# A change to a kernel

A Trainium2 kernel in raw Bass. Each change is traced through the code before it is run; then its result is given, and at the end why.

## The inputs

From the reference program:

~~~python
D_MODEL = 1024
BATCH = 1
SEQ = 512
DEPTH = 2
N_MIXERS = 2
HEAD_DIM = 64
V_DIM = 2 * HEAD_DIM
N_HEADS = D_MODEL // V_DIM
QK_WIDTH = N_HEADS * 2 * HEAD_DIM
V_WIDTH = N_HEADS * V_DIM
ROT_DIM = HEAD_DIM // 4
ROPE_THETA = 500000.0
Q_BLOCK = 128
CONV_WIDTH = 3
CONV_DIM = D_MODEL
D_FF = 4 * D_MODEL
EPS = 1e-6
N_ATTN = (DEPTH + 1) // 2
N_CONV = DEPTH // 2
N_A_LAYERS = DEPTH // 2
N_B_LAYERS = DEPTH - N_A_LAYERS
DN_ALPHA = (2 * DEPTH) ** 0.25
DN_BETA = (8 * DEPTH) ** -0.25
SSD_EXPAND = 2
SSD_D_INNER = SSD_EXPAND * D_MODEL
SSD_HEAD_DIM = 64
SSD_N_HEADS = SSD_D_INNER // SSD_HEAD_DIM
SSD_N_GROUPS = 8
SSD_HEADS_PER_GROUP = SSD_N_HEADS // SSD_N_GROUPS
SSD_D_STATE = 128
SSD_CONV = 4
SSD_CHUNK = 128
SSD_GN = SSD_N_GROUPS * SSD_D_STATE
SSD_CONV_DIM = SSD_D_INNER + 2 * SSD_GN
SSD_IN_DIM = 2 * SSD_D_INNER + 2 * SSD_GN + SSD_N_HEADS
SSD_DT_MIN = 0.001
SSD_DT_MAX = 0.1
MLA_N_HEADS = D_MODEL // 128
MLA_Q_RANK = 384
MLA_KV_RANK = 256
MLA_NOPE = 128
def setup_inputs(seed=0):
    out = dict(first_inputs(seed))
    for name, value in second_inputs(seed + 1).items():
        if name != "x":
            out[name + "_2"] = value
    return out
def setup_inputs(seed=0):
    import zlib
    import numpy as np
    out = dict(_drawn_inputs(seed))
    spreads = {}
    factors = {'attn_lambda_q2': 8.0,
     'norm_mlp_post': 3.092,
     'ssd_conv_b_2': 8.0,
     'ssd_D_2': 8.0,
     'ssd_norm_g_2': 8.0,
     'kv_norm_g_2': 8.0,
     'kv_up_k_2': 3.083,
     'q_down_proj_2': 2.676,
     'q_norm_g_2': 8.0,
     'q_up_proj_2': 2.731,
     'ffn_conv_b_2': 6.678}
    for name, (base, spread) in spreads.items():
        noise = np.random.default_rng([zlib.crc32(name.encode()), seed]).standard_normal(out[name].shape)
        drawn = base * np.exp(spread * noise) if base else spread * noise
        out[name] = __import__('jax').numpy.asarray(drawn.astype(out[name].dtype))
    for name, factor in factors.items():
        out[name] = (out[name] * factor).astype(out[name].dtype)
    return out
~~~

## The kernel

This version passes the check below. Parts that the changes do not touch are left out, as marked.

~~~python
import math
from contextlib import ExitStack, contextmanager
import numpy as np
import concourse.bass as bass
from concourse import mybir
F32 = mybir.dt.float32
F32R = mybir.dt.float32r
I32 = mybir.dt.int32
ACT = mybir.ActivationFunctionType
ALU = mybir.AluOpType
AX_X = mybir.AxisListType.X
P = 128
T = 512
TB = T // P
D = 1024
DT_ = D // P
# ... lines 17 to 23 left out
HALF_ROT = 8
# ... lines 25 to 36 left out
FFN_T = FFN // P
FFN_HALVES = (10, 12)
MLA_NOPE, MLA_ROPE = 128, 64
# ... lines 40 to 62 left out
class Stage:
    def __init__(self, name, iters, slabs, ring):
        self.name, self.iters, self.slabs, self.ring = name, iters, slabs, ring
        self.first = None
# ... lines 67 to 71 left out
class Slab:
    def __init__(self, slot, k, width, source, use, freed):
        self.slot, self.k, self.width, self.source, self.use, self.freed = slot, k, width, source, use, freed
def loop(eng, n, start=0):
    return range(start, n)
SECTIONS = ("attention", "mlp 0", "conv", "mlp 1", "ssd", "ffn 0", "mla", "ffn 1")
def program(nc, a, out, sections=SECTIONS):
# ... lines 79 to 83 left out
    xT = sb("xT", [P, DT_, T])
    acc = sb("acc", [P, DT_, T])
# ... lines 86 to 101 left out
    tmp = sb("tmp", [P, 6, T])
# ... lines 103 to 106 left out
    ps = ctx.enter_context(nc.psum_tensor("ps", [P, 8, T], F32))
# ... lines 108 to 112 left out
    stat4, rstd4, half4 = sm[:, 0:4], sm[:, 4:8], sm[:, 8:12]
# ... lines 114 to 120 left out
    half_mean, shift_left, shift_sq = (ln[:, 4 * k:4 * k + 4] for k in range(3))
    def new(name):
        return ctx.enter_context(nc.semaphore(name))
    class s:
# ... lines 125 to 130 left out
        shifted = new("shifted")
        ln_small = new("ln_small")
        pre_sq = new("pre_sq")
        pre_sum = new("pre_sum")
        pre_stat = new("pre_stat")
# ... lines 136 to 140 left out
        cross_bc = new("cross_bc")
        acc_sq = new("acc_sq")
        half_sum = new("half_sum")
        factor_done = new("factor_done")
# ... lines 145 to 155 left out
        x_new = new("x_new")
# ... lines 157 to 270 left out
    def v(name, j=0):
        if isinstance(j, int):
            return vec[:, V[name] + j:V[name] + j + 1]
        return vec[:, bass.ds(j + V[name], 1)]
# ... lines 275 to 296 left out
    for section in sections:
# ... lines 298 to 307 left out
        elif section.startswith("mlp"):
            layer = int(section[-1])
# ... lines 310 to 313 left out
        elif section.startswith("ffn"):
            layer = int(section[-1])
# ... lines 316 to 379 left out
    def load_slabs(sp, first, end, behind=None):
# ... lines 381 to 391 left out
    class Split:
        def __init__(self):
            self.hi_next = self.lo_next = 0
# ... lines 395 to 452 left out
    def tally(name, n):
        tallies[name] = tallies.get(name, 0) + n
        return tallies[name] - n
    class Dense:
        def __init__(self, st, xh, xl, parts, ready, kind, gather=None, from_parts=False, tail=0):
            self.gather, self.from_parts, self.tail = gather, from_parts, tail
            self.shift = gather == "sums"
            self.st, self.xh, self.xl, self.parts, self.ready, self.kind = st, xh, xl, parts, ready, kind
            self.tiles = len(st.slabs) // parts
            self.ring = 4 if tail else min(self.tiles, 4)
            self.bank = 4 if parts > 1 or (self.tiles > 4 and not tail) else 0
            self.full = DT_ - tail
            self.before = acc_before[0]
            acc_before[0] += self.full
            if self.shift:
                self.f0, self.sh0 = next_tally("gathered"), tally("shifted", DT_)
                self.v0 = {x: tally(x, n) for x, n in (("cross_stat", 3), ("cross_var", 3), ("cross_bc", 5))}
                self.sum_bank = 3 if parts > 1 else 7
            self.g0 = tally("sq_sum", self.full + 1 + 2 * tail) if gather else 0
            self.sq0 = tally("acc_sq", self.full + 2 * tail) if gather else 0
# ... lines 473 to 509 left out
        def tensor(self, pe):
            st = self.st
            for n, i, t in self.order()[self.early:]:
# ... lines 513 to 515 left out
                for q in range(self.parts):
                    pos = t * self.parts + q
                    multiply(pe, st, pos, i, ps[:, self.bank_of(n), :], self.xh, self.xl, x0, first=q == 0,
                             last=q == self.parts - 1, ready=self.between(pe, n, x0), j0=self.rows.get(n, 0))
# ... lines 520 to 548 left out
        def shift_spread(self, pe):
# ... lines 550 to 553 left out
            end.then_inc(s.cross_bc, 1)
        def shift_mean(self, dve):
# ... lines 556 to 558 left out
            dve.wait_ge(s.cross_bc, self.v0["cross_bc"] + 1)
        def shifts(self):
            return (2, 3, 4, 5, 0, 1, 6, 7) if self.ahead else (2, 0, 1, 3, 4, 5, 6, 7)
        def shift_tile(self, dve, n):
            shift = ps[:, self.sum_bank, :]
# ... lines 564 to 568 left out
        def wait_shift(self, eng, n):
            eng.wait_ge(s.shifted, self.sh0 + self.shifts().index(n) + 1)
# ... lines 571 to 657 left out
        def evict(self, dve, n, po, cols=slice(0, T)):
# ... lines 659 to 666 left out
        def vector(self, dve):
# ... lines 668 to 672 left out
            for j, i, t in self.order():
# ... lines 674 to 683 left out
                if self.gather:
                    dve.wait_ge(s.acc_sq, j + (self.sq0 + 1))
                    src = tmp[:, 4 + j % 2, :]
                    dve.wait_ge(s.sq_sum, j + (SEED + self.g0 + 1))
                    dve.tensor_tensor(gather, gather, src, ALU.add).then_inc(s.sq_sum, 1)
# ... lines 689 to 692 left out
        def done(self, eng, j):
            eng.wait_ge(s.acc_done, SEED + self.before + j + 1)
    tiles_before = [0]
    hidden_before = [0]
    class Up:
        def __init__(self, st, h, norm):
            self.norm = norm
            self.st, self.h, self.tiles = st, h, 4
            self.before = tiles_before[0]
            tiles_before[0] += self.tiles * st.iters
            self.hid = hidden_before[0]
            hidden_before[0] += self.tiles * st.iters
            self.sq = squares_before[0]
            squares_before[0] += self.tiles * st.iters
# ... lines 707 to 718 left out
        def scalar(self, act):
            for i in loop(act, self.st.iters):
                for t in range(4):
# ... lines 722 to 728 left out
                    act.activation(tile(bh, 4 * i + t), tmp[:, 2 + t % 2, :], ACT.Copy).then_inc(s.hid_hi, 1)
        def vector(self, dve):
            for i in loop(dve, self.st.iters):
                for t in range(4):
# ... lines 733 to 736 left out
                    dve.tensor_tensor(tile(bl, 4 * i + t), tmp[:, 2 + t % 2, :],
                                      tile(bh, 4 * i + t).bitcast(F32), ALU.subtract).then_inc(s.hid_lo, 1)
# ... lines 739 to 749 left out
    def half_columns(half):
        return slice(half * T // 2, (half + 1) * T // 2)
    class Reduction:
# ... lines 753 to 755 left out
        def __init__(self, n, width, eps, bank, bank_in=7, squares=None):
            self.bank_in = bank_in
            self.n, self.scale, self.eps, self.bank = n, 1.0 / width, eps, bank
            self.r, self.s0, self.p = Reduction.count, Reduction.stats, Reduction.pows
            self.q0 = Reduction.sq
            Reduction.count += 1
            Reduction.stats += n
            Reduction.pows += 1
            Reduction.sq += squares or n
        sq = 0
        def square(self, act, j, src, to):
            act.wait_ge(s.stat_used, SEED + self.s0 + j - 1)
            act.activation(tmp[:, to, :], src, ACT.Square).then_inc(s.stat_in, 1)
        def stat(self, pe, j):
            pe.wait_ge(s.stat_in, self.q0 + j + 1)
            src = tmp[:, 4 + j % 2, :]
# ... lines 772 to 779 left out
        def gpsimd(self, pool):
            pool.wait_ge(s.var_done, self.r + 1)
            pool.tensor_tensor(rstd4, stat4, half4, ALU.pow).then_inc(s.rstd_done, 1)
        def ready(self, eng):
            eng.wait_ge(s.bc_done, self.r + 1)
    class Deferred:
        def __init__(self, gain, layer):
            self.gain, self.layer = gain, layer
            self.h = tally("h", 2 * DT_)
            self.p0, self.a0 = tally("pre_sq", DT_), tally("pre_sum", DT_)
            self.s0 = tally("pre_stat", 1)
            self.f = tally("factor", 2)
        def square(self, act, j):
            if j > 1:
                act.wait_ge(s.pre_sum, self.a0 + j - 1)
            act.activation(tmp[:, 4 + j % 2, :], xT[:, j, :], ACT.Square).then_inc(s.pre_sq, 1)
        def add_up(self, pool, j):
            pool.wait_ge(s.pre_sq, self.p0 + j + 1)
            if j == 0:
                pool.tensor_copy(gather, tmp[:, 4, :]).then_inc(s.pre_sum, 1)
            else:
                pool.wait_ge(s.pre_sum, self.a0 + j)
                pool.tensor_tensor(gather, gather, tmp[:, 4 + j % 2, :], ALU.add).then_inc(s.pre_sum, 1)
        def stat(self, pe):
            pe.wait_ge(s.pre_sum, self.a0 + DT_)
# ... lines 805 to 807 left out
            end.then_inc(s.pre_stat, 1)
        def vector(self, dve):
            dve.wait_ge(s.pre_stat, self.s0 + 1)
            dve.tensor_scalar(r_two, ps[:, 7, 0:4], 1.0 / D, EPS, ALU.mult, ALU.add).then_inc(s.factor_done, 1)
            dve.wait_ge(s.factor_done, self.f + 1)
            dve.scalar_tensor_tensor(r_four, r_two, EPS, r_two, ALU.mult, ALU.mult).then_inc(s.factor_done, 1)
        def wait_factor(self, eng):
            eng.wait_ge(s.factor_done, self.f + 2)
        def ready(self, pe, k):
            pe.wait_ge(s.h_lo, self.h + k + 1)
    class DeferredSpread:
        def __init__(self, gain, layer):
            self.gain, self.layer = gain, layer
            self.red = Reduction(DT_ + 1, D, EPS, 7, bank_in=5, squares=DT_)
            self.h = tally("h", 2 * DT_)
        def ready(self, pe, k):
            pe.wait_ge(s.h_lo, self.h + k + 1)
    class Plain:
        gain = None
        def __init__(self):
            self.h = tally("h", 2 * DT_)
        def ready(self, pe, k):
            pe.wait_ge(s.h_lo, self.h + k + 1)
    class PreNorm:
        BANK = 4
        def __init__(self, gain, layer):
            self.gain, self.layer = gain, layer
            self.h = tally("h", DT_)
            self.g0, self.sq0 = tally("sq_sum", DT_ + 1), tally("acc_sq", DT_)
            self.v0 = {x: tally(x, 1) for x in ("cross_stat", "cross_var", "cross_rstd", "cross_bc")}
        def g(self, j):
            return v(self.gain, self.layer * DT_ + j)
        def scalar(self, act):
            split.hi(act, 1)
            act.wait_ge(s.vec_in, 16)
            for j in range(DT_):
                x_loaded(act, j)
                act.activation(hh[:, j, :], xT[:, j, :], ACT.Copy, scale=self.g(j)).then_inc(s.h_hi, 1)
                if j % 4 == 3:
                    split.hi(act, 2 + j // 4)
            for j in range(DT_):
                act.wait_ge(s.sq_sum, SEED + self.g0 + j)
                act.activation(ps[:, j % 2, :], xT[:, j, :], ACT.Square).then_inc(s.acc_sq, 1)
# ... lines 851 to 854 left out
        def vector(self, dve):
# ... lines 856 to 858 left out
            for j in range(DT_):
                dve.wait_ge(s.h_hi, self.h + j + 1)
                dve.scalar_tensor_tensor(hl[:, j, :], xT[:, j, :], self.g(j), hh[:, j, :].bitcast(F32), ALU.mult,
                                         ALU.subtract).then_inc(s.h_lo, 1)
# ... lines 863 to 876 left out
        def spread(self, pe):
# ... lines 878 to 880 left out
            end.then_inc(s.cross_bc, 1)
        def tables(self, dve):
            dve.wait_ge(s.cross_bc, self.v0["cross_bc"] + 1)
# ... lines 884 to 888 left out
        def gpsimd(self, pool):
            split.lo(pool, 3)
            pool.wait_ge(s.cross_var, self.v0["cross_var"] + 1)
            pool.tensor_tensor(rstd4, stat4, half4, ALU.pow).then_inc(s.cross_rstd, 1)
        def ready(self, pe, k):
            pe.wait_ge(s.h_lo, self.h + k + 1)
    class Crossing:
        STAT, SPREAD = (5, 9)
        def __init__(self, gain, layer, dense, then):
            self.gain, self.layer, self.dense, self.then = gain, layer, dense, then
            self.next = None
            d = dense
            self.tail = list(range(DT_ - d.tail, DT_))
            self.split_at = d.st.end
            if d.parts > 1:
                self.bank = {(0, 7): 7, (1, 7): 4}
                self.scratch = 6
            else:
                self.bank = {(0, 6): 4, (0, 7): 5, (1, 6): 6, (1, 7): 7}
                self.scratch = 4
            n = 2 * d.tail
            self.m0, self.e0 = tally("tail_mm", d.tail), tally("tail_acc", n)
# ... lines 911 to 916 stand in the diff
            d = self.dense
            st, cols = d.st, half_columns(half)
            for n in self.tail:
                i, t = n // d.tiles, n % d.tiles
                po = ps[:, self.bank[half, n], cols]
                self.bank_free(pe, half, n)
                x0 = 0
                for q in range(d.parts):
# ... lines 925 to 927 left out
                    for j in range(slab.k):
                        w = slice(j * slab.width, (j + 1) * slab.width)
                        end = product(pe, po, wh[:, slab.slot, w], wl[:, slab.slot, w], d.xh[:, x0 + j, cols],
                                      d.xl[:, x0 + j, cols], x0 + j == 0, q == d.parts - 1 and j == slab.k - 1)
# ... lines 932 to 938 left out
        def bank_free(self, pe, half, n):
# ... lines 940 to 942 left out
            if d.shift and d.parts == 1 and not d.ahead:
# ... lines 944 to 946 left out
        def head_products(self, pe, half):
            parts = self.next.head(pe)
            cols = half_columns(half)
# ... lines 950 to 967 left out
        def tensor(self, pe):
# ... lines 969 to 978 left out
            if not self.next:
# ... lines 980 to 991 left out
        def tail_square(self, act, half, n):
            bank, cols, k = self.bank[half, n], half_columns(half), self.number(half, n)
            act.wait_ge(s.tail_acc, self.e0 + k + 1)
            act.activation(ps[:, bank, cols], acc[:, n, cols], ACT.Square).then_inc(s.acc_sq, 1)
        def scalar(self, act):
            split.hi(act, self.split_at + self.ahead())
            for n in self.tail:
# ... lines 999 to 1011 stand in the diff
        def ahead(self):
            return self.next.ahead if self.next else 0
        def tail_out(self, dve, half, n):
            d, k = self.dense, self.number(half, n)
            if half == 0:
# ... lines 1017 to 1019 left out
            cols = half_columns(half)
            d.evict(dve, n, ps[:, self.bank[half, n], cols], cols).then_inc(s.tail_acc, 1)
        def tail_sum(self, dve, half, n):
            k, cols = self.number(half, n), half_columns(half)
            dve.wait_ge(s.acc_sq, self.q0 + k + 1)
            dve.wait_ge(s.sq_sum, self.a0 + k)
            room = self.squares[:, cols]
            dve.tensor_tensor(room, room, ps[:, self.bank[half, n], cols], ALU.add).then_inc(s.sq_sum, 1)
        def vector(self, dve):
            for n in self.tail:
                self.tail_out(dve, 0, n)
                self.tail_sum(dve, 0, n)
            self.variance(dve, 0)
            for j in range(self.early_firsts):
                self.first(dve, 0, j)
# ... lines 1035 to 1041 stand in the diff
                        self.first_low(dve)
# ... lines 1043 to 1049 stand in the diff
                        self.tail_out(dve, 1, DT_ - 1)
                    if half == 0 and j == total:
                        self.tail_sum(dve, 1, DT_ - 1)
                    if half == 0 and j == factor:
                        self.variance(dve, 1)
        early_firsts = 0
        def spread_mean(self, pe, half):
            pass
        def power(self, pool, half):
            b = slice(2 * half, 2 * half + 2)
            pool.wait_ge(s.cross_var, self.v1 + half + 1)
            pool.tensor_tensor(rstd4[:, b], stat4[:, b], half4[:, b], ALU.pow).then_inc(s.cross_rstd, 1)
        def low(self, eng, half, j):
            cols = half_columns(half)
            eng.wait_ge(s.h_hi, self.then.h + half * DT_ + j + 1)
            eng.tensor_tensor(hl[:, j, cols], self.source(j)[:, cols], hh[:, j, cols].bitcast(F32),
                              ALU.subtract).then_inc(s.h_lo, 1)
        def gpsimd(self, pool):
            if self.dense.ahead:
                split.lo(pool, self.split_at + self.ahead() - 1)
                self.power(pool, 0)
                split.lo(pool, self.split_at + self.ahead())
            else:
# ... lines 1073 to 1079 stand in the diff
                self.low(pool, 0, j)
                if j == 3:
                    self.power(pool, 1)
            split.lo(pool, self.split_at + self.ahead() + 1)
            for j in range(DT_):
                self.low(pool, 1, j)
            split.lo(pool, self.split_at + self.ahead() + self.next.more)
        def done(self, eng, j, half=1):
            eng.wait_ge(s.x_new, self.x + half * DT_ + j + 1)
    class SquareCrossing(Crossing):
        squares = gather
        def __init__(self, gain, layer, dense, then, factor=None):
            super().__init__(gain, layer, dense, then())
            self.factor = factor
            self.s1, self.v1, self.b1 = tally("cross_stat", 2), tally("cross_var", 2), tally("cross_bc", 2)
            self.n = tally("norm", 2 * DT_)
# ... lines 1096 to 1102 left out
        def spread(self, pe, half):
            bank = self.bank[half, DT_ - 1]
            pe.wait_ge(s.cross_rstd, self.r0 + half + 1)
            for b in (2 * half, 2 * half + 1):
                end = pe.transpose(ps[:, bank, b * P:(b + 1) * P], rstd4[:, b:b + 1].to_broadcast([P, P]), ident)
            end.then_inc(s.cross_bc, 1)
        def source(self, j):
            return acc[:, j, :] if self.then.gain else xT[:, j, :]
        def high(self, act, half, j):
            cols = half_columns(half)
            act.wait_ge(s.x_new, self.x + half * DT_ + j + 1)
            if self.then.gain:
                g = v(self.then.gain, self.then.layer * DT_ + j)
                if half == 0 and j == 0:
                    act.activation(hh[:, j, cols], xT[:, j, cols], ACT.Copy, scale=g).then_inc(s.h_hi, 1)
                    return
                act.activation(hh[:, j, cols], xT[:, j, cols], ACT.Copy, scale=g)
                act.activation(acc[:, j, cols], xT[:, j, cols], ACT.Copy, scale=g).then_inc(s.h_hi, 1)
            else:
                act.activation(hh[:, j, cols], xT[:, j, cols], ACT.Copy).then_inc(s.h_hi, 1)
        def first_value(self, dve):
            pass
        def first_low(self, dve):
# ... lines 1126 to 1128 left out
            cols = half_columns(0)
            dve.wait_ge(s.h_hi, self.then.h + 1)
            dve.scalar_tensor_tensor(hl[:, 0, cols], xT[:, 0, cols], v(self.then.gain, self.then.layer * DT_),
                                     hh[:, 0, cols].bitcast(F32), ALU.mult, ALU.subtract).then_inc(s.h_lo, 1)
        def variance(self, dve, half):
# ... lines 1134 to 1136 left out
            if self.factor:
                self.factor.wait_factor(dve)
# ... lines 1139 to 1142 left out
        def first(self, dve, half, j):
            cols = half_columns(half)
            if j == 0:
                dve.wait_ge(s.cross_bc, self.b1 + half + 1)
            room = ps[:, self.scratch, 256 * (j % 2):256 * (j % 2) + 256]
            dve.scalar_tensor_tensor(room, acc[:, j, cols], v(self.gain, self.layer * DT_ + j),
                                     ps[:, self.bank[half, DT_ - 1], cols], ALU.mult, ALU.mult).then_inc(s.normed, 1)
        def second(self, dve, half, j):
            cols, k = half_columns(half), half * DT_ + j
            room = ps[:, self.scratch, 256 * (j % 2):256 * (j % 2) + 256]
            dve.wait_ge(s.normed, self.n + k + 1)
            dve.tensor_tensor(xT[:, j, cols], xT[:, j, cols], room, ALU.add).then_inc(s.x_new, 1)
    class LayerCrossing(Crossing):
        squares = gather2
        def __init__(self, gain, bias, layer, dense, last=False):
            super().__init__(gain, layer, dense, None if last else Plain())
            self.bias = bias
            self.s1, self.v1, self.b1 = (dense.v0[x] + 1 for x in ("cross_stat", "cross_var", "cross_bc"))
            self.n, self.c0 = tally("norm", 2 * DT_), tally("shifted", 2 * DT_)
            self.l0 = tally("ln_small", 4)
            self.f1 = dense.f0 + dense.summed()
            if dense.ahead:
# ... lines 1165 to 1170 stand in the diff
                pe.wait_ge(s.shifted, self.dense.sh0 + DT_)
        def stat(self, pe, half):
            n0 = half * T // 2
            parts = [(gather, 0)] + [(acc[:, n, :], 0) for n in range(self.dense.summed(), DT_)] + [(gather2, 2)]
            pe.wait_ge(s.gathered, self.f1)
            if half and self.dense.parts == 1:
                pe.wait_ge(s.sq_sum, self.a0 + self.number(1, DT_ - 2) + 1)
            for k, (src, to) in enumerate(parts):
                if k == 1:
                    pe.wait_ge(s.tail_acc, self.e0 + self.number(half, DT_ - 1) + 1)
                if src is gather2:
                    pe.wait_ge(s.sq_sum, self.a0 + self.number(half, DT_ - 1) + 1)
                for b in range(2):
                    c = n0 + b * P
                    end = pe.matmul(self.sums(half, to + b), src[:, c:c + P], ones[:, 0:1],
# ... lines 1186 to 1188 left out
        def spread_half(self, pe, half, src, to):
            for b in range(2):
                c = 2 * half + b
                end = pe.transpose(to[:, b * P:(b + 1) * P], src[:, c:c + 1].to_broadcast([P, P]), ident)
            return end
        def mean(self, half):
            bank = self.bank[half, DT_ - 1] if half else 5 if self.dense.parts > 1 else self.bank[0, DT_ - 2]
            return ps[:, bank, half_columns(1 - half)]
        def rstd(self, half):
            return ps[:, self.bank[half, DT_ - 1], half_columns(half)]
# ... lines 1199 to 1214 stand in the diff
                act.activation(hh[:, j, cols], acc[:, j, cols], ACT.Identity, bias=b, scale=g).then_inc(s.h_hi, 1)
                if k == 0:
                    return
            act.activation(xT[:, j, cols], acc[:, j, cols], ACT.Identity, bias=b, scale=g).then_inc(s.x_new, 1)
        def first_value(self, dve):
            cols = half_columns(0)
            g, b = v(self.gain, self.layer * DT_), v(self.bias, self.layer * DT_)
            dve.wait_ge(s.normed, self.n + 1)
            dve.tensor_scalar(xT[:, 0, cols], acc[:, 0, cols], g, b, ALU.mult, ALU.add).then_inc(s.x_new, 1)
        def first_low(self, dve):
            self.low(dve, 0, 0)
        def low(self, eng, half, j):
            self.done(eng, j, half)
            super().low(eng, half, j)
        def variance(self, dve, half):
            dve.wait_ge(s.cross_stat, self.s1 + half + 1)
            b = slice(2 * half, 2 * half + 2)
            dve.tensor_scalar(shift_left[:, b], self.sums(half, 0, 2), 1.0 / D, None, ALU.mult)\
                .then_inc(s.ln_small, 1)
            dve.wait_ge(s.ln_small, self.l0 + 2 * half + 1)
            dve.scalar_tensor_tensor(shift_sq[:, b], self.sums(half, 0, 2), 1.0 / D, shift_left[:, b], ALU.mult,
                                     ALU.mult).then_inc(s.ln_small, 1)
            dve.wait_ge(s.ln_small, self.l0 + 2 * half + 2)
            dve.scalar_tensor_tensor(stat4[:, b], self.sums(half, 2, 2), 1.0 / D, shift_sq[:, b], ALU.mult,
# ... lines 1239 to 1252 stand in the diff
    SCORED = {3: (1, 2), 2: (5, 6), 0: (5, 6), 1: (8, 8)}
    MAXED = {3: 1, 2: 3, 0: 3, 1: 4}
    SCORE = {(c, 3): (c, 0) for c in range(2)} | {(c, 2): (2 + c, 0) for c in range(2)}
    SCORE |= {(c, 0): (2 + c, 384) for c in range(2)} | {(c, 1): (4, 256 * c) for c in range(2)}
    def score_place(h, c, b):
        return (6, 0) if (c, b) == (1, 1) and 0 < h < HEADS - 1 else SCORE[c, b]
    POFF = {0: 0, 1: 128, 2: 384, 3: 768}
    def attended(eng_transpose, src, done):
        for kt in (0, 1, 3, 2):
            bank, off = TRI[kt]
            for b in range(kt, TB):
                end = eng_transpose(ps[:, bank, off + (b - kt) * P:off + (b - kt + 1) * P],
                                    src[:, POFF[b] + kt * P:POFF[b] + (kt + 1) * P], ident)
            if kt != 1:
                end.then_inc(done, 1)
    class DiffAttention:
# ... lines 1269 to 1272 left out
        def __init__(self, st, h):
            self.st, self.h = st, h
# ... lines 1275 to 1328 left out
        def rotate(self, sp, h, c):
# ... lines 1330 to 1334 left out
            for base in (0, 64):
                for half in range(2):
                    to, src = (slice(base + x * HALF_ROT, base + (x + 1) * HALF_ROT) for x in (half, 1 - half))
                    sp.dma_start(tmp[to, 3 + c, :], tmp[src, c, :]).then_inc(s.rotated[c], 16)
# ... lines 1339 to 1349 left out
        def tensor(self, pe):
# ... lines 1351 to 1355 left out
            for c in range(3):
                multiply(pe, self.st, c, 0, ps[:, 5 + c, :], hh, hl, 0,
                         ready=(lambda j: self.h.ready(pe, j), None, norm)[c])
# ... lines 1359 to 1398 left out
        def exps(self, act, h):
            for n, b in enumerate(ORDER):
                act.wait_ge(s.negmax, 4 * h + MAXED[b])
                for c in range(2):
                    bank, off = score_place(h, c, b)
                    w = (b + 1) * P
                    act.activation(self.prob[c][:, POFF[b]:POFF[b] + w], ps[:, bank, off:off + w], ACT.Exp,
                                   bias=nm[:, 2 * n + c:2 * n + c + 1], scale=64 ** -0.5,
                                   accum_out=den[:, 2 * n + c:2 * n + c + 1]).then_inc(s.exp_done, 1)
        def raw(self, act, h, c, more=True):
            wait_product(act, self.st, c, h)
            act.activation(tmp[:, c, :], ps[:, 5 + c, :], ACT.Copy).then_inc(s.raw_done, 1)
            if more:
                hi_after(act, self.st, c, h)
        def probs_hi(self, act, h):
            for b in range(3):
                act.wait_ge(s.at_done, 3 * h + b + 1)
                act.activation(bh[:, self.A_ + b, 0:TRI_W[b]], ps[:, b, 0:TRI_W[b]], ACT.Copy).then_inc(s.at_hi, 1)
# ... lines 1417 to 1421 left out
        def qk_hi(self, act, h):
            act.wait_ge(s.rope_done, 6 * h + 3)
            act.activation(bh[:, self.Q_, :], tmp[:, 0, :], ACT.Copy).then_inc(s.qk_hi, 1)
            act.wait_ge(s.rope_done, 6 * h + 6)
            act.activation(bh[:, self.K_, :], tmp[:, 1, :], ACT.Copy).then_inc(s.qk_hi, 1)
        def v_hi(self, act, h):
            act.wait_ge(s.vt_done, h + 1)
            act.wait_ge(s.cross_rstd, 1)
            for b in range(TB):
                k = slice(b * P, (b + 1) * P)
                act.activation(bh[:, self.V_, k], ps[:, 7, k], ACT.Copy, scale=rstd4[:, b:b + 1]).then_inc(s.v_hi, 1)
        def out_hi(self, act, h):
            act.wait_ge(s.ot_done, h + 1)
            act.activation(tile(bh, h), ps[:, 7, :], ACT.Copy, scale=subg).then_inc(s.ot_hi, 1)
# ... lines 1436 to 1487 left out
        def probs_lo(self, dve, h):
            for b in range(3):
                dve.wait_ge(s.at_hi, 3 * h + b + 1)
                w = slice(0, TRI_W[b])
                dve.tensor_tensor(bl[:, self.A_ + b, w], ps[:, b, w], bh[:, self.A_ + b, w].bitcast(F32),
                                  ALU.subtract).then_inc(s.at_lo, 1)
# ... lines 1494 to 1508 left out
        def qk_lo(self, dve, h):
            dve.wait_ge(s.qk_hi, 2 * h + 1)
            dve.tensor_tensor(bl[:, self.Q_, :], tmp[:, 0, :], bh[:, self.Q_, :].bitcast(F32),
                              ALU.subtract).then_inc(s.qk_lo, 1)
            dve.wait_ge(s.qk_hi, 2 * h + 2)
            dve.tensor_tensor(bl[:, self.K_, :], tmp[:, 1, :], bh[:, self.K_, :].bitcast(F32),
                              ALU.subtract).then_inc(s.qk_lo, 1)
        def v_low(self, dve, h):
            dve.wait_ge(s.v_hi, TB * h + TB)
            for b in range(TB):
                k = slice(b * P, (b + 1) * P)
                dve.scalar_tensor_tensor(bl[:, self.V_, k], ps[:, 7, k], rstd4[:, b:b + 1],
                                         bh[:, self.V_, k].bitcast(F32), ALU.mult, ALU.subtract).then_inc(s.v_lo, 1)
        def out_lo(self, dve, h):
            dve.wait_ge(s.ot_hi, h + 1)
            dve.scalar_tensor_tensor(tile(bl, h), ps[:, 7, :], subg, tile(bh, h).bitcast(F32),
                                     ALU.mult, ALU.subtract).then_inc(s.ot_lo, 1)
# ... lines 1526 to 1559 left out
        def ready(self, pe, k):
            pe.wait_ge(s.ot_lo, SEED + k + 1)
    class ShortConv:
        r, r_squared = cb[:, 0, :], cb[:, 1, :]
        def __init__(self, st, h):
            self.st, self.h = st, h
            self.hid = hidden_before[0]
            hidden_before[0] += DT_
# ... lines 1568 to 1584 left out
        def scalar(self, act):
            for j in range(DT_):
                act.wait_ge(s.stat_used, SEED + self.h.red.s0 + j - 1)
                act.activation(ps[:, 6 + j % 2, :], xT[:, j, :], ACT.Square).then_inc(s.stat_in, 1)
            for i in loop(act, 4):
                for u in range(2):
                    if i == 0 and u == 0:
                        split.hi(act, self.st.at(2, 1))
                        self.h.red.ready(act)
                        act.activation(self.r, ps[:, 7, :], ACT.Copy).then_inc(s.conv_factor, 1)
                        act.activation(self.r_squared, ps[:, 7, :], ACT.Square).then_inc(s.conv_factor, 1)
                    act.wait_ge(s.conv_u, 2 * i + (SEED + u + 1))
                    act.activation(tmp[:, 3 * u + 2, :], tmp[:, 3 * u + 1, :], ACT.Copy,
                                   scale=v("conv_w", 16 + 2 * i + u)).then_inc(s.conv_scaled, 1)
                    hi_after(act, self.st, 3 * u + 1, i)
                    act.wait_ge(s.gated, 2 * i + (SEED + u + 1))
                    act.activation(tile(bh, 2 * i + u), tmp[:, 3 * u, :], ACT.Copy).then_inc(s.hid_hi, 1)
# ... lines 1602 to 1622 left out
        def vector(self, dve):
# ... lines 1624 to 1626 left out
            for i in loop(dve, 4):
                for u in range(2):
# ... lines 1629 to 1647 left out
                    dve.tensor_tensor(tile(bl, 2 * i + u), t0, tile(bh, 2 * i + u).bitcast(F32),
                                      ALU.subtract).then_inc(s.hid_lo, 1)
# ... lines 1650 to 1652 left out
    class GatedUp:
        def __init__(self, st, layer, tile0, h):
            self.fresh = tile0 == 0
            self.st, self.w0, self.b0, self.h = st, layer * 3 * 2 * FFN_T + tile0, layer * 2 * FFN_T + tile0, h
            self.before = tally("ffn_bank", 4 * st.iters)
            self.n = tally("ffn_tiles", 2 * st.iters)
            self.hid = hidden_before[0]
            hidden_before[0] += 2 * st.iters
# ... lines 1661 to 1674 left out
        def scalar(self, act):
            for i in loop(act, self.st.iters):
                for u in range(2):
                    act.wait_ge(s.hid_lo, 2 * i + (self.hid + u - 1))
                    for n in range(2):
                        wait_product(act, self.st, 2 * u + n, i)
                        act.activation(tmp[:, 3 * u + n, :], ps[:, 2 * u + n, :], ACT.Identity,
                                       bias=v("ffn_b", 2 * i + (self.b0 + n * FFN_T + u)),
                                       scale=self.taps(n, 2, i, u)).then_inc(s.ffn_scaled, 1)
                        hi_after(act, self.st, 2 * u + n, i)
                    act.wait_ge(s.conv_read, 4 * i + (SEED + self.before + 2 * u + 1))
                    act.activation(tmp[:, 3 * u + 2, :], tmp[:, 3 * u, :], ACT.Tanh, scale=0.5).then_inc(s.ffn_gate, 1)
# ... lines 1687 to 1709 left out
    class Latents:
# ... lines 1711 to 1713 left out
        scale = (MLA_NOPE + MLA_ROPE) ** -0.5
        q_scale = oss
        def __init__(self, st, h):
            self.st, self.h = st, h
            self.kv = Reduction(2, KV_RANK, EPS, 6)
            self.q = Reduction(3, Q_RANK, EPS, 6)
            self.v0 = {x: tally(x, 2) for x in ("cross_var", "cross_rstd")}
            self.b0 = tally("cross_bc", 1)
# ... lines 1722 to 1864 left out
    class LatentAttention:
# ... lines 1866 to 1871 left out
        scale = (MLA_NOPE + MLA_ROPE) ** -0.5
        def __init__(self, st, lat):
            self.st, self.lat = st, lat
# ... lines 1875 to 1981 left out
        def exps(self, act, h):
            for n, b in enumerate((3, 2, 0, 1)):
# ... lines 1984 to 1986 left out
                act.activation(self.prob[:, POFF[b]:POFF[b] + w], ps[:, bank, off:off + w], ACT.Exp,
                               bias=nm[:, n:n + 1], scale=Latents.q_scale[:, b:b + 1],
# ... lines 1989 to 2007 left out
        def value_views(self):
            for n, bank in enumerate(self.V_BANK):
                for e in range(2):
                    src = ps[:, bank, :].rearrange("p (b e c) -> p b e c", b=2, e=2)[:, :, e, :]
# ... lines 2012 to 2113 left out
        def ready(self, pe, k):
# ... lines 2115 to 2117 left out
    class StepSizes:
        def __init__(self, st, ssd):
            self.st, self.ssd = st, ssd
# ... lines 2121 to 2198 left out
    class Ssd:
# ... lines 2200 to 2206 left out
        def __init__(self, st, half, steps, before):
            self.before = before
            self.st, self.g0, self.i0, self.steps = st, GROUPS // 2 * half, half, steps
        def bank_of(self, i, pos):
            return (4, 6, 7)[pos - 3] if i + self.g0 == 0 and pos > 2 else pos % 3
        def project(self, pe, i, pos, ready=None):
# ... lines 2213 to 2329 left out
        def scaled(self, act, i, n):
# ... lines 2331 to 2338 left out
            act.activation(tmp[:, 1 + n, :], ps[:, self.bank_of(i, n), :], ACT.Identity, bias=self.conv_col(i, n, 4),
                           scale=self.conv_col(i, n, 3)).then_inc(s.sc_scaled, 1)
# ... lines 2341 to 2348 left out
        def bc_high(self, act, i, n):
# ... lines 2350 to 2352 left out
            act.activation(bh[:, self.B_ + n, :], tmp[:, 1 + n, :], ACT.Copy).then_inc(s.bc_hi, 1)
# ... lines 2354 to 2361 left out
        def x_copy(self, act, i):
            for c in range(2):
                act.wait_ge(s.x_nat, 2 * (i + self.g0) + c + 1)
                act.activation(self.x_turned[:, c, :], ps[:, 3 + c, :], ACT.Copy).then_inc(s.x_copied, 1)
        def head_exps(self, act, j, k):
# ... lines 2367 to 2369 left out
            for r in range(TB):
# ... lines 2371 to 2373 left out
                act.activation(e, e, ACT.Exp, bias=neg_cum[:, c:c + 1]).then_inc(s.e_done, 1)
        def y_copy(self, act, i, p):
# ... lines 2376 to 2378 left out
            act.activation(self.y[p], ps[:, 6, :], ACT.Copy).then_inc(s.y_copied, 1)
# ... lines 2380 to 2389 left out
        def y_high(self, act, i):
            for p in range(2):
                act.wait_ge(s.y_norm, 2 * (i + self.g0) + p + 1)
                act.activation(tile(bh, 2 * i + p), self.y[p], ACT.Copy).then_inc(s.y_hi, 1)
# ... lines 2394 to 2462 left out
        def mask_sums(self, eng, j, pair):
            eng.wait_ge(s.decay_in[pair], 32 * (j + 1))
            for k in (2 * pair, 2 * pair + 1):
                flat = self.decay[k].rearrange("p a t -> p (a t)")
                for blocks in (self.decay[k][:, 0:2, 0:P], flat[:, 896:1152].rearrange("p (a t) -> p a t", a=2)):
                    eng.tensor_tensor(blocks, blocks, causal, ALU.add).then_inc(s.e_arg, 1)
# ... lines 2469 to 2494 left out
        def bc_low(self, dve, i, n):
            dve.wait_ge(s.bc_hi, 2 * (i + self.g0) + n + 1)
            dve.tensor_tensor(bl[:, self.B_ + n, :], tmp[:, 1 + n, :], bh[:, self.B_ + n, :].bitcast(F32),
                              ALU.subtract).then_inc(s.bc_lo, 1)
# ... lines 2499 to 2528 left out
        def y_low(self, dve, i):
            j = i + self.g0
            for p in range(2):
                dve.wait_ge(s.y_hi, 2 * j + p + 1)
                dve.tensor_tensor(tile(bl, 2 * i + p), self.y[p], tile(bh, 2 * i + p).bitcast(F32),
                                  ALU.subtract).then_inc(s.y_lo, 1)
# ... lines 2535 to 2613 left out
        def ready(self, pe, k):
            pe.wait_ge(s.y_lo, SEED + 2 * self.g0 + k + 1)
    class Start:
        def __init__(self, norm):
            self.norm = norm
# ... lines 2619 to 2639 left out
        def vector(self, dve):
# ... lines 2641 to 2657 left out
            dve.scalar_tensor_tensor(lam, self.norm.attention.lam_exp, -LAMBDA_INIT, lam2[:, 0:1],
                                     ALU.add, ALU.subtract).then_inc(s.lam_done, 1)
            dve.wait_ge(s.lam_done, 5)
        def scalar(self, act):
            self.norm.scalar(act)
        def tensor(self, pe):
            pass
        def gpsimd(self, pool):
            self.norm.gpsimd(pool)
            split.lo(pool, lead(stream[0]))
# ... lines 2668 to 2680 stand in the diff
    def add(step):
        steps.append(step)
        return step
    x, h, d = None, None, None
    for n, section in enumerate(sections):
        last = n == len(sections) - 1
        following = "" if last else sections[n + 1]
# ... lines 2688 to 2693 left out
        if section == "attention":
# ... lines 2695 to 2697 left out
            d = att.out = add(Dense(st_o, bh, bl, 1, att.ready, "copy", "squares", tail=2))
            d.begin(2, (5, 6, 3, 0, 1, 2))
            crossing = add(SquareCrossing("mix_post", 0, d, next_input))
            x, h = crossing.done, crossing.then
        elif section == "conv":
            hid = hidden_before[0]
            crossing.next = add(ShortConv(st_conv, h))
            d = add(Dense(st_cout, bh, bl, 1, hidden_ready(hid), "copy", "squares", tail=2))
            crossing = add(SquareCrossing("mix_post", 1, d, next_input))
            x, h = crossing.done, crossing.then
        elif section.startswith("mlp"):
            layer = int(section[-1])
# ... lines 2710 to 2718 left out
            crossing = add(SquareCrossing("mlp_post", layer, d, next_input, factor=norm))
            x, h = crossing.done, crossing.then
        elif section.startswith("ffn"):
            layer = int(section[-1])
            for half in range(2):
                up, down = st_ffn[layer, half]
                hid = hidden_before[0]
                first = add(GatedUp(up, layer, half * FFN_HALVES[0], h))
                if half == 0:
                    crossing.next = first
                kind = ("residual",) if half == 0 else ("add", "sums", False, 1)
                d = add(Dense(down, bh, bl, 2, hidden_ready(hid), *kind))
            h = crossing = add(LayerCrossing("ln_ffn_g", "ln_ffn_b", layer, d, last=last))
            x = h.done
        elif section == "mla":
            crossing.next = add(Latents(st_lat, h))
            lat = add(LatentAttention(st_mla, crossing.next))
            d = lat.out = add(Dense(st_mo, bh, bl, 1, lat.ready, "residual", "sums", tail=2))
            d.begin(2, (4, 7, 0, 1, 2, 3))
            h = crossing = add(LayerCrossing("ln_mix_g", "ln_mix_b", 1, d))
            x = h.done
        elif section == "ssd":
            sizes = add(StepSizes(st_dt, st_ssd[0][0]))
            crossing.next = sizes
            for half in range(2):
                ssd = add(Ssd(st_ssd[half][0], half, sizes, d))
                kind = ("residual", None, True) if half == 0 else ("add", "sums", False, 2)
                d = ssd.out = add(Dense(st_ssd[half][1], bh, bl, 1, ssd.ready, *kind))
# ... lines 2747 to 2753 stand in the diff
            steps[0].sync(sp)
            def behind(sp, n):
                h, c = divmod(n - RING - att.st.first, 3)
                if 0 <= h < HEADS and c < 2:
                    att.rotate(sp, h, c)
                if slabs[n].freed == st_ssd[0][0].at(4, 0):
# ... lines 2760 to 2768 left out
            steps[-1].sync(sp)
        @block.gpsimd
        def _(pool):
# ... lines 2772 to 2774 left out
            for step in steps[:-1]:
                step.gpsimd(pool)
        @block.scalar
        def _(act):
            for step in steps[:-1]:
# ... lines 2780 to 2842 left out
        for half in range(2):
# ... lines 2844 to 2864 left out
~~~

## The check

Each version is built for the chip and then run in the instruction-level simulator with its race detector on. The run must end, and the outputs must be finite and agree with the reference within bounds. A version can fail by a data race, a semaphore race, a deadlock, NaN or inf, wrong values, a read of memory that it has not written, or a refusal by the build. The simulator fills memory that was never written with NaN and refuses most reads of bytes that still belong to an earlier tile.

## Change 1, to the kernel above

~~~diff
--- before.py
+++ after.py
@@ -911,6 +911,7 @@
             self.q0, self.a0 = d.sq0 + d.full, SEED + d.g0 + d.full + 1
             self.r0 = tally("cross_rstd", 2)
             self.x = tally("x", 2 * DT_)
+            self.own = DT_
         def number(self, half, n):
             return half * len(self.tail) + n - self.tail[0]
         def tail_products(self, pe, half):
@@ -999,13 +1000,15 @@
                 self.tail_square(act, 0, n)
             for n in self.tail[:-1]:
                 self.tail_square(act, 1, n)
-            for j in range(DT_):
+            for j in range(self.own):
+                if not self.next:
+                    self.copy_factors(act, j)
                 self.high(act, 0, j)
                 if j == (1 if self.next else 0):
                     self.tail_square(act, 1, DT_ - 1)
             if self.next:
                 split.hi(act, self.split_at + self.ahead() + 1)
-            for j in range(DT_):
+            for j in range(self.own):
                 self.high(act, 1, j)
             if self.next:
                 split.hi(act, self.split_at + self.ahead() + self.next.more)
@@ -1035,7 +1038,7 @@
             for n in self.tail[:-1]:
                 self.tail_out(dve, 1, n)
             for half in range(2):
-                for j in range(DT_):
+                for j in range(self.own):
                     if half or j >= self.early_firsts:
                         self.first(dve, half, j)
                     if half == 0 and j == 1 and self.next:
@@ -1043,7 +1046,7 @@
                     self.second(dve, half, j)
                     if half == 0 and j == 0 and self.next:
                         self.first_value(dve)
-                    out, total, factor = (1, 2, 5) if self.next else (0, 1, 3)
+                    out, total, factor = (1, 2, 5) if self.next else (0, 1, 2)
                     if half == 0 and j == out:
                         for n in self.tail[:-1]:
                             self.tail_sum(dve, 1, n)
@@ -1073,7 +1076,7 @@
                 split.lo(pool, self.split_at + self.ahead())
                 self.power(pool, 0)
             if not self.next:
-                self.power(pool, 1)
+                self.last_tiles(pool)
                 return
             pool.wait_ge(s.h_lo, self.then.h + 1)
             for j in range(1, DT_):
@@ -1165,6 +1168,11 @@
                 self.STAT, self.SPREAD = 11, 15
             tally("gathered", dense.summed())
             self.h = 0 if last else self.then.h
+            if last:
+                self.own = DT_ - 2
+                tally("cross_bc", 4)
+                self.copied, self.sub0, self.mul0, self.out0 = (tally(x, 4) for x in ("factor", "pre_stat",
+                                                                                      "pre_sum", "pre_sq"))
         def bank_free(self, pe, half, n):
             super().bank_free(pe, half, n)
             if self.dense.parts == 1 and (half, n) == (1, DT_ - 1):
@@ -1199,16 +1207,67 @@
         def spread_mean(self, pe, half):
             pe.wait_ge(s.ln_small, self.l0 + 2 * half + 1)
             self.spread_half(pe, half, shift_left, self.mean(half)).then_inc(s.cross_bc, 1)
+            self.spread_again(pe, half, 0, shift_left)
         def spread(self, pe, half):
             pe.wait_ge(s.cross_rstd, self.r0 + half + 1)
             self.spread_half(pe, half, rstd4, self.rstd(half)).then_inc(s.cross_bc, 1)
+            self.spread_again(pe, half, 1, rstd4)
         def sums(self, half, first, count=1):
             bank, at = 6 if self.dense.parts > 1 else self.bank[1, DT_ - 2] if half else 0, T // 2 + 4 * half + first
             return ps[:, bank, at:at + count]
+        def second_spread(self, n):
+            return ps[:, 2 + n, half_columns(0)]
+        def spread_again(self, pe, half, n, src):
+            if not self.next:
+                if half:
+                    pe.wait_ge(s.factor_done, self.copied + n + 1)
+                self.spread_half(pe, half, src, self.second_spread(n)).then_inc(s.cross_bc, 1)
+        def copy_of(self, half, n):
+            return tmp[:, half, half_columns(n)]
+        def copy_factors(self, act, j):
+            def copy(half, n, ready):
+                act.wait_ge(s.cross_bc, self.b1 + ready)
+                act.activation(self.copy_of(half, n), self.second_spread(n), ACT.Copy).then_inc(s.factor_done, 1)
+            if j == 0:
+                copy(0, 0, 2)
+                copy(0, 1, 4)
+            if j == 4:
+                copy(1, 0, 6)
+            if j == 5:
+                copy(1, 1, 8)
+        def last_tiles(self, pool):
+            def shift(half, k):
+                m = acc[:, self.own + k, half_columns(half)]
+                pool.wait_ge(s.factor_done, self.copied + 2 * half + 1)
+                pool.tensor_tensor(m, m, self.copy_of(half, 0), ALU.subtract).then_inc(s.pre_stat, 1)
+            def scale(half, k):
+                j, cols = self.own + k, half_columns(half)
+                m = acc[:, j, cols]
+                pool.wait_ge(s.factor_done, self.copied + 2 * half + 2)
+                pool.wait_ge(s.pre_stat, self.sub0 + 2 * half + k + 1)
+                pool.tensor_tensor(m, m, self.copy_of(half, 1), ALU.mult).then_inc(s.pre_sum, 1)
+                pool.wait_ge(s.pre_sum, self.mul0 + 2 * half + k + 1)
+                g, b = v(self.gain, self.layer * DT_ + j), v(self.bias, self.layer * DT_ + j)
+                pool.tensor_scalar(xT[:, j, cols], m, g, b, ALU.mult, ALU.add).then_inc(s.pre_sq, 1)
+            shift(0, 0)
+            shift(0, 1)
+            scale(0, 0)
+            self.power(pool, 1)
+            scale(0, 1)
+            shift(1, 0)
+            shift(1, 1)
+            scale(1, 0)
+            scale(1, 1)
+        LAST_ORDER = (0, 1, 2, 6, 3, 4, 5, 7)
+        def last_done(self, eng, j, half):
+            if j < self.own:
+                eng.wait_ge(s.x_new, self.x + half * self.own + j + 1)
+            else:
+                eng.wait_ge(s.pre_sq, self.out0 + 2 * half + j - self.own + 1)
         def source(self, j):
             return xT[:, j, :]
         def high(self, act, half, j):
-            cols, k = half_columns(half), half * DT_ + j
+            cols, k = half_columns(half), half * self.own + j
             act.wait_ge(s.normed, self.n + k + 1)
             g, b = v(self.gain, self.layer * DT_ + j), v(self.bias, self.layer * DT_ + j)
             if self.next:
@@ -1239,14 +1298,14 @@
                                      ALU.subtract).then_inc(s.cross_var, 1)
         def first(self, dve, half, j):
             if j == 0:
-                dve.wait_ge(s.cross_bc, self.b1 + (4 if half else 1))
+                dve.wait_ge(s.cross_bc, self.b1 + ((4 if self.next else 7) if half else 1))
             m = acc[:, j, half_columns(half)]
             dve.tensor_tensor(m, m, self.mean(half), ALU.subtract).then_inc(s.shifted, 1)
         def second(self, dve, half, j):
-            k = half * DT_ + j
+            k = half * self.own + j
             m = acc[:, j, half_columns(half)]
             if j == 0:
-                dve.wait_ge(s.cross_bc, self.b1 + 2 * half + 2)
+                dve.wait_ge(s.cross_bc, self.b1 + (2 * half + 2 if self.next else 4 * half + 3))
             dve.wait_ge(s.shifted, self.c0 + k + 1)
             dve.tensor_tensor(m, m, self.rstd(half), ALU.mult).then_inc(s.normed, 1)
     ORDER = (3, 2, 0, 1)
@@ -2668,13 +2727,13 @@
     def x_loaded(eng, j):
         eng.wait_ge(s.x_in[j // 2], 16)
     class Finish:
-        def __init__(self, waits):
-            self.waits = waits
+        def __init__(self, crossing):
+            self.crossing = crossing
         def sync(self, sp):
             for half in range(2):
                 cols = half_columns(half)
-                for j in range(DT_):
-                    self.waits(sp, j, half)
+                for j in self.crossing.LAST_ORDER:
+                    self.crossing.last_done(sp, j, half)
                     sp.dma_start(out[j * P:(j + 1) * P, cols], xT[:, j, cols]).then_inc(s.out_done, 16)
             sp.wait_ge(s.out_done, 16 * 2 * DT_)
     steps = []
@@ -2747,7 +2806,7 @@
                 d.begin(3, ((3, 4, 5, 6, 3, 4, 5, 6), (0, 1, 2, 3, 4, 5))[half], half == 1)
             h = crossing = add(LayerCrossing("ln_mix_g", "ln_mix_b", 0, d))
             x = h.done
-    steps.append(Finish(x))
+    steps.append(Finish(crossing))
     with nc.Block() as block:
         @block.sync
         def _(sp):
~~~

### Trace

1. Hunks in order.
   - `Crossing.__init__` gains `self.own = DT_`.
   - `Crossing.scalar` loops over `self.own` and calls `copy_factors` where there is no next stage.
   - `Crossing.vector` loops over `self.own`; the last crossing runs `variance(dve, 1)` at j = 2 instead of 3.
   - `gpsimd` calls `last_tiles(pool)` in place of `power(pool, 1)`.
   - `LayerCrossing.__init__`, if last: `own = 6`, plus tallies of 4 on cross_bc, factor, pre_stat, pre_sum and pre_sq.
   - `spread_mean` and `spread` are followed by `spread_again` into banks 2 and 3, columns 0:256.
   - New: `copy_of` (tmp rows 0 and 1), `copy_factors`, `last_tiles`, `LAST_ORDER`, `last_done`.
   - `high` and `second` count by `own`; `first` and `second` wait on new cross_bc values.
   - `Finish` takes the crossing and stores in a new order.

2. Geometry of the last crossing. Section "ffn 1" builds `Dense(down, bh, bl, 2, ..., "add", "sums", False, 1)`, so tail = [7], parts = 2, bank = {(0,7): 7, (1,7): 4}, and the sums lie in bank 6. The mean spreads are bank 5 columns 256:512 (half 0) and bank 4 columns 0:256 (half 1). The rstd spreads are bank 7 columns 0:256 and bank 4 columns 256:512. The new second spreads, banks 2 and 3, coincide with none of these.

3. cross_bc by hand, from b1. PE raises half 0: mean +1, second mean +2, rstd +3, second rstd +4. Half 1 gives +5, +6, +7, +8. The exact lines of `tensor` that order the calls are left out, but the old waits b1+1, b1+2 and b1+4 imply mean 0, rstd 0, then half 1.
   - DVE `first`: b1+1 and b1+7. Mean 1 and rstd 1 share bank 4, and +7 follows both writes, so DVE does not read bank 4 during a PE write to it.
   - `second`: `4 * half + 3` gives +3 and +7, both right.
   - ACT copies wait at +2, +4, +6 and +8, each its own second spread.

4. Could PE overwrite bank 2 or 3 while ACT still reads it? In half 1, `pe.wait_ge(s.factor_done, self.copied + n + 1)` needs copy(0,0) for n = 0 and copy(0,1) for n = 1. These are factor_done increments 1 and 2 on ACT in program order. Within a half, PE moves on to bank 7 or 4, then bank 3, while ACT reads bank 2. No same-bank meeting arises.

5. Who used banks 2 and 3 before? Bank 3 is `sum_bank` for parts > 1, read by `shift_tile` on DVE. The half 0 rewrite of bank 3 follows cross_rstd, which follows cross_var from a DVE instruction after tile 7 was evicted. The shift order ends with tile 7, and ScalarE/VectorE queues are strict FIFO by the Trainium skill's PSUM page. Bank 2 was used by `GatedUp` (`ps[:, 2 * u + n, :]`); its outputs feed hid_lo, and the down products that consume them precede the statistics. Ordered.

6. tmp rows 0 and 1: `copy_of(half, n)` is `tmp[:, half, half_columns(n)]`. `GatedUp` used rows 3u+n earlier and is drained through hid_lo. The Dense gather of squares reads rows 4 and 5. The four copies fill four disjoint regions, each written once, so Pool never sees a rewrite. The body of `evict` is left out.

7. Reused semaphores. `Deferred` tallies pre_sq 8, pre_sum 8, pre_stat 1 and factor 2 per instance, and emits 8, 8, 1 and 2 increments. The bases of the new tallies therefore equal the values reached. Could an old wait be met by new increments? All earlier waits lie in the mlp sections, which every engine in the chain has passed before the last crossing. Other users of these names, if any, are in omitted lines.

8. Pool's order: shifts (0,0), (0,1), (1,0), (1,1) give pre_stat 1 to 4; `sub0 + 2 * half + k + 1` names the same numbers. Scales run (0,0), (0,1), (1,0), (1,1), giving pre_sum and pre_sq 1 to 4, and `last_done` for j = 6 or 7 waits `out0 + 2 * half + j - 6 + 1`: 1, 2, 3, 4. In-place steps each wait for the previous one's own increment.

9. acc tiles 6 and 7: does Pool write under a reader? `shift(0, k)` needs copied+1, hence cross_bc b1+2, hence ln_small from `variance(dve, 0)`, hence cross_stat after PE has read half 0's columns. `shift(1, k)` needs copied+3, hence b1+6, hence the half 1 variance, which follows `tail_square(1, 7)` and `stat(1)`. While Pool works on columns 0:256, DVE's `tail_out(1, 7)` writes 256:512. DVE loops j only through 5.

10. Deadlock. ACT at j = 0 waits b1+2 and b1+4 before `high(0, 0)`. The old `high(0, 0)` already needed rstd 0 spread, and the half 0 second spreads wait for nothing from ACT. Then ACT squares (1,7); DVE at j = 1 runs `tail_sum`, at j = 2 waits cross_stat s1+2 in `variance`. PE's `stat(1)` needs tail_acc from j = 0 and sq_sum from j = 1, both earlier on DVE.
    - ln_small then releases mean 1. Its second spread wants copied+1, already done.
    - Pool's `power(pool, 1)` sits behind shift(0,0), shift(0,1) and scale(0,0), which need only copied+1 and +2.
    - That gives cross_rstd r0+2, rstd 1, b1+7 and b1+8. ACT at j = 4 and j = 5 waits for +6 and +8, needing neither DVE after j = 2 nor ACT's own later work. The cycle does not close.

11. Moved variance: does j = 2 outrun `tail_sum`? It runs at j == total == 1, before the test for factor in later iterations. The inputs are in place.

12. Counts with own = 6: k = 6·half + j. shifted, normed and x_new each see 12 increments. Last: half 1, j = 5 gives k = 11, wait +12, met. Non-last crossings keep own = 8, and `done` with DT_ is used only by them. `Finish` issues 16 stores, matching `16 * 2 * DT_`; LAST_ORDER is a permutation of 0..7.

13. Legality: Pool touches acc, tmp, xT and vec in SBUF only; the PSUM spreads go through ACT because GpSimd cannot reach PSUM. `tensor_scalar` takes two fp32 [P, 1] pointers from vec. Pool's vec read is ordered behind ACT's earlier vec wait through factor_done. xT tiles 6 and 7 have their earlier residual readers behind the down product.

14. Values: tiles 6 and 7 get (acc − mean)·rstd·g + b, the same formula as ACT's Identity path.

15. Weighing: no fault was found. The riskiest access is PE's half 1 rewrite of banks 2 and 3, closed by `pe.wait_ge(s.factor_done, self.copied + n + 1)`; next come the reused semaphore bases, closed by the tallies as far as printed. The forecast is a pass, with residual doubt in the omitted `tensor` order.

Verdict before the run: it passes the check (chance of passing: 85 in 100).

### Result

The version passed the check. It also gave the right result on a Trainium2 chip.

## Why change 1 passed

A near version failed with a data race:

~~~text
PsumBankConflict: PSUM bank conflict (core 0): Activation READ(ps) and the earlier DVE READ(ps) both use PSUM bank 5, partitions 0-31, and nothing orders them: the earlier instruction is DVE instruction #2054 and engine Activation is only synchronized with DVE instructions through #2050.
Prior Instruction I-10031 : DVE TensorTensor out=[dt.float32@acc_set+512:[[4096, 128], [1, 256]]] in=[dt.float32@acc_set+512:[[4096, 128], [1, 256]], dt.float32@ps_set+2816:[[4096, 128], [1, 256]]] op=AluOpType.subtract  update:S[shifted]++1
[cut]
~~~

From that version to this one (the hunks that bear on the fault; 2 others are left out):

~~~diff
--- before.py
+++ after.py
@@ -1171,5 +1171,6 @@
             if last:
                 self.own = DT_ - 2
-                self.copied, self.sub0, self.mul0, self.out0 = (tally(x, 4) for x in ("factor_done", "pre_stat",
+                tally("cross_bc", 4)
+                self.copied, self.sub0, self.mul0, self.out0 = (tally(x, 4) for x in ("factor", "pre_stat",
                                                                                       "pre_sum", "pre_sq"))
         def bank_free(self, pe, half, n):
@@ -1207,23 +1208,32 @@
             pe.wait_ge(s.ln_small, self.l0 + 2 * half + 1)
             self.spread_half(pe, half, shift_left, self.mean(half)).then_inc(s.cross_bc, 1)
+            self.spread_again(pe, half, 0, shift_left)
         def spread(self, pe, half):
             pe.wait_ge(s.cross_rstd, self.r0 + half + 1)
             self.spread_half(pe, half, rstd4, self.rstd(half)).then_inc(s.cross_bc, 1)
+            self.spread_again(pe, half, 1, rstd4)
         def sums(self, half, first, count=1):
             bank, at = 6 if self.dense.parts > 1 else self.bank[1, DT_ - 2] if half else 0, T // 2 + 4 * half + first
             return ps[:, bank, at:at + count]
+        def second_spread(self, n):
+            return ps[:, 2 + n, half_columns(0)]
+        def spread_again(self, pe, half, n, src):
+            if not self.next:
+                if half:
+                    pe.wait_ge(s.factor_done, self.copied + n + 1)
+                self.spread_half(pe, half, src, self.second_spread(n)).then_inc(s.cross_bc, 1)
         def copy_of(self, half, n):
             return tmp[:, half, half_columns(n)]
         def copy_factors(self, act, j):
-            def copy(half, n, ready, src):
+            def copy(half, n, ready):
                 act.wait_ge(s.cross_bc, self.b1 + ready)
-                act.activation(self.copy_of(half, n), src, ACT.Copy).then_inc(s.factor_done, 1)
+                act.activation(self.copy_of(half, n), self.second_spread(n), ACT.Copy).then_inc(s.factor_done, 1)
             if j == 0:
-                copy(0, 0, 1, self.mean(0))
-                copy(0, 1, 2, self.rstd(0))
+                copy(0, 0, 2)
+                copy(0, 1, 4)
             if j == 4:
-                copy(1, 0, 3, self.mean(1))
+                copy(1, 0, 6)
             if j == 5:
-                copy(1, 1, 4, self.rstd(1))
+                copy(1, 1, 8)
         def last_tiles(self, pool):
             def shift(half, k):
~~~

ACT and DVE both need the spread mean and rstd, and reading them from the same PSUM bank is where this could most easily break.

The near version copied straight from DVE's operands, with `copy(0, 0, 1, self.mean(0))`. Its message shows DVE's input at `ps_set+2816`, which is 5·512 + 256, so bank 5 columns 256:512. The output `acc_set+512` is tile 1, so this is `first(0, 1)`. The Activation instruction is cut from the message; it is likely that copy, the printed ACT read of `mean(0)`. Both engines wait only on PE's `cross_bc`, which does not order them with each other.

Here `spread_again` writes a second spread, and the copy reads `self.second_spread(n)`, that is `ps[:, 2 + n, half_columns(0)]`. ACT therefore reads banks 2 and 3, while DVE reads 5, 7 and 4. Reuse in half 1 is held by `pe.wait_ge(s.factor_done, self.copied + n + 1)`.

That wait needs a true base. `Deferred` counts `factor_done` under `tally("factor", 2)`; the near version's new name `"factor_done"` would restart the count at 0, so waits could pass early.

The deciding rule is in the message and in the Trainium skill's PSUM page, which measured ACT and DVE reads of one bank and quadrant colliding.

The trace in hindsight. The forecast was right. 

Steps 2 and 3 together decided it: the second spreads lie in banks 2 and 3, apart from DVE's 5, 7 and 4. No step asked outright whether an ACT read and a DVE read may share a bank, which is what broke the near version; step 15 ranked PE's rewrite of banks 2 and 3 first instead. That rewrite is real and closed by the line quoted in step 4.

Step 7's claim about the bases holds because of the name `"factor"`. Steps 3, 5, 6, 7 and 10 rested partly on left-out lines: the order of calls in `tensor`, earlier use of the banks, `evict` and other users of the semaphores. The simulator pass settles those doubts for this build, and the chip run gave the right result.

To carry over. When another engine is given a copy of a value held in PSUM, check that it does not read the same bank and quadrant as the first reader without an order between them, and that a reused semaphore's base is tallied under the name its other users count by.
